# A change to a kernel

A Trainium2 kernel in raw Bass. Each change is traced through the code before it is run; then its result is given, and at the end why.

## The inputs

From the reference program:

~~~python
D_MODEL = 1024
BATCH = 1
SEQ = 512
DEPTH = 1
DEC_BATCH = 1
DEC_SEQ = 32
PAST_LEN = 256
CHUNK = 64
N_META = 16
D_CONV = D_MODEL
CONV_K = 31
N_HEADS = 16
HEAD_DIM = D_MODEL // N_HEADS
D_ATTN = N_HEADS * HEAD_DIM
D_FF = 4 * D_MODEL
Q_BLOCK = 128
EPS = 1e-6
ATTN_SCALE = HEAD_DIM ** -0.5
OFF_Q = 2 * D_CONV
OFF_K = OFF_Q + D_ATTN
OFF_V = OFF_K + D_ATTN
OFF_G = OFF_V + D_ATTN
D_IN = OFF_G + 2 * D_MODEL
kernel_name = "stickbreak_conformer_hybrid_step"
_drawn_inputs = setup_inputs
def setup_inputs(seed: int = 0) -> dict:
    key = jax.random.key(seed)
    ks = jax.random.split(key, 20)
    nrm = jax.random.normal
    f32 = jnp.float32
    return {
        "x_prompt": nrm(ks[0], (BATCH, SEQ, D_MODEL), f32),
        "x_sample": nrm(ks[1], (DEC_BATCH, DEC_SEQ, D_MODEL), f32),
        "cache_k": nrm(ks[2], (DEPTH, DEC_BATCH, PAST_LEN, N_HEADS, HEAD_DIM), f32),
        "cache_v": nrm(ks[3], (DEPTH, DEC_BATCH, PAST_LEN, N_HEADS, HEAD_DIM), f32),
        "cache_conv": 0.5 * nrm(ks[4], (DEPTH, DEC_BATCH, CONV_K - 1, D_CONV), f32),
        "meta": nrm(ks[5], (N_META, D_MODEL), f32),
        "g_mix": 1.0 + 0.1 * nrm(ks[6], (DEPTH, D_MODEL), f32),
        "w_in": nrm(ks[7], (DEPTH, D_MODEL, D_IN), f32) * D_MODEL ** -0.5,
        "w_dw": nrm(ks[8], (DEPTH, CONV_K, D_CONV), f32) * CONV_K ** -0.5,
        "b_dw": 0.02 * nrm(ks[9], (DEPTH, D_CONV), f32),
        "g_ln_conv": 1.0 + 0.1 * nrm(ks[10], (DEPTH, D_CONV), f32),
        "b_ln_conv": 0.02 * nrm(ks[11], (DEPTH, D_CONV), f32),
        "w_pw2": nrm(ks[12], (DEPTH, D_CONV, D_MODEL), f32) * D_CONV ** -0.5,
        "w_out": nrm(ks[13], (DEPTH, D_MODEL, D_MODEL), f32) * D_MODEL ** -0.5,
        "g_mlp": 1.0 + 0.1 * nrm(ks[14], (DEPTH, D_MODEL), f32),
        "w_up": nrm(ks[15], (DEPTH, D_MODEL, D_FF), f32) * D_MODEL ** -0.5,
        "w_down": nrm(ks[16], (DEPTH, D_FF, D_MODEL), f32) * D_FF ** -0.5,
        "g_final": 1.0 + 0.1 * nrm(ks[17], (D_MODEL,), f32),
    }
def setup_inputs(seed=0):
    import zlib
    import numpy as np
    out = dict(_drawn_inputs(seed))
    spreads = {}
    factors = {'b_dw': 4.637, 'b_ln_conv': 8.0}
    for name, (base, spread) in spreads.items():
        noise = np.random.default_rng([zlib.crc32(name.encode()), seed]).standard_normal(out[name].shape)
        drawn = base * np.exp(spread * noise) if base else spread * noise
        out[name] = __import__('jax').numpy.asarray(drawn.astype(out[name].dtype))
    for name, factor in factors.items():
        out[name] = (out[name] * factor).astype(out[name].dtype)
    return out
~~~

## The kernel

This version passes the check below. Parts that the changes do not touch are left out, as marked.

~~~python
from contextlib import ExitStack
import concourse.bass as bass
from concourse import mybir
P = 128
ACT = mybir.ActivationFunctionType
ALU = mybir.AluOpType
F32 = mybir.dt.float32
F32R = mybir.dt.float32r
BF16 = mybir.dt.bfloat16
D = 1024
KC = D // P
HEADS, HD = 16, 64
# ... lines 13 to 21 left out
KEYS = 5 * P
# ... lines 23 to 29 left out
T_Q, T_K, T_KC, T_V, T_VT, T_A, T_B, T_G = range(8)
# ... lines 31 to 44 left out
BACK = ((2 * P, P), (3 * P, P), (0, P), (P, P), (SEQ, DEC))
LAST_GROUP = N_GROUPS - 1
def build(nc, x_prompt, x_sample, cache_k, cache_v, cache_conv, meta, g_mix, w_in, w_dw, b_dw,
# ... lines 48 to 65 left out
    with ExitStack() as ctx:
        def sb(name, shape, dt=F32, where=ctx):
            return where.enter_context(nc.sbuf_tensor(name, shape, dt))
        def sem(name):
            return ctx.enter_context(nc.semaphore(name))
# ... lines 71 to 100 left out
        LOWER, UPPER = slice(0, P // 2), slice(P // 2, P)
# ... lines 102 to 104 left out
        sums, sums_both = ring_end(w_raw)[LOWER], ring_end(w_hi)
# ... lines 106 to 117 left out
        vT = sb("vT", [P, KEYS], where=loop)
# ... lines 119 to 148 left out
        q_twice = sb("q_twice", [P, 2, OUTTOK], F32R, where=loop)
        loop.close()
        post = ExitStack()
        gate_c = sb("gate_c", [P, KC, OUTTOK], where=post)
        part = sb("part", [P, 2, OUTTOK], where=post)
        rows_back = ExitStack()
        y_tok = sb("y_tok", [P, 5, D], where=rows_back)
        rows_back.close()
        s_hi = sb("s_hi", [P, KC, OUTTOK], F32R, where=post)
        s_lo = sb("s_lo", [P, KC, OUTTOK], F32R, where=post)
        post.close()
        mid.close()
        dense = ctx.enter_context(nc.psum_tensor("dense", [P, 2, 2, 512], F32))
        z = ctx.enter_context(nc.psum_tensor("z", [P, 4, 512], F32))
        pv = z[:, 3]
        rstd_x = z[:, 2:4].rearrange("p a c -> p (a c)")[:, 0:TOK]
        x_loaded = [sem(f"x_loaded{t}") for t in range(X_TILES)]
        rows_loaded = sem("rows_loaded")
        raw_loop = [sem(f"raw_loop{n}") for n in range(LOOP_UNITS)]
        raw_post = [sem(f"raw_post{n}") for n in range(4)]
        ck_loaded, cv_loaded = sem("ck_loaded"), sem("cv_loaded")
        hi_done = sem("hi_done")
        lo_done = [sem(f"lo_done{n}") for n in range(RING)]
        lo_first = [sem(f"lo_first{n}") for n in range(RING_LOOP)]
        lo_post = sem("lo_post")
        tile_done = sem("tile_done")
        emptied = [sem("emptied0"), sem("emptied1")]
        consts, mats = sem("consts"), sem("mats")
        rows_turned, rows_kept = sem("rows_turned"), sem("rows_kept")
        sq_done, root_done, diag_done, spread = (sem(n) for n in ("sq_done", "root_done", "diag_done", "spread"))
        fold_step, fold_done = sem("fold_step"), sem("fold_done")
        sums_step, sums_done, sumshi_done = sem("sums_step"), sem("sums_done"), sem("sumshi_done")
        eps_set, mean_kept = sem("eps_set"), sem("mean_kept")
        ln_step, rstd_done = sem("ln_step"), sem("rstd_done")
        n32_done, nhi_done, r_ready = sem("n32_done"), sem("nhi_done"), sem("r_ready")
        cur_done = sem("cur_done")
        qhi_done, khi_done = sem("qhi_done"), sem("khi_done")
        q_doubled = sem("q_doubled")
        a_kept, gb_abs, gb_exp, gb_ln, gb_log, gb_done = (sem(n) for n in ("a_kept", "gb_abs", "gb_exp", "gb_ln", "gb_log", "gb_done"))
        ga_abs, ga_exp, ga_ln, ga_log, ga_done = (sem(n) for n in ("ga_abs", "ga_exp", "ga_ln", "ga_log", "ga_done"))
        glu_done, tap_done, y_done = sem("glu_done"), sem("tap_done"), sem("y_done")
        q_kept, ckT_kept, k_kept, v_kept = sem("q_kept"), sem("ckT_kept"), sem("k_kept"), sem("v_kept")
# ... lines 191 to 196 stand in the diff
        sumy_done, mean_done, centred, ysq_done, ssum_done = (sem(n) for n in ("sumy_done", "mean_done", "centred", "ysq_done", "ssum_done"))
        var_done, u_done, silu_done, s_ready = (sem(n) for n in ("var_done", "u_done", "silu_done", "s_ready"))
        m_done, mhi_done, m_ready = (sem(n) for n in ("m_done", "mhi_done", "m_ready"))
        x2sq_done, x2sum_done, ss2_done = (sem(n) for n in ("x2sq_done", "x2sum_done", "ss2_done"))
        h2_ready, u32_done, uhi_done, u_ready = (sem(n) for n in ("h2_ready", "u32_done", "uhi_done", "u_ready"))
        fin_done = sem("fin_done")
        xg_done, turned, half_kept = sem("xg_done"), sem("turned"), sem("half_kept")
        parts_kept, xg_ahead, xg_last = sem("parts_kept"), sem("xg_ahead"), sem("xg_last")
        y_by_dve, y_by_act, y_out = sem("y_by_dve"), sem("y_by_act"), sem("y_out")
        zeroed = sem("zeroed")
        def tile(i, t):
            return X_TILES + LOOP_TILES * i + t
        LOOP_USES = N_LOOP // RING_LOOP - 1
        def lows_of_loop(i, u):
            return 16 * ((LOOP_UNITS // RING_LOOP) * i + u // RING_LOOP)
        LAST_LANDED = [16 * (LOOP_USES + 1)] * RING_LOOP + [16]
        def lows_of_post(g, n):
            return 4 * g + n + 1 - RING
        UNIT_TILE = (T_Q, T_K, T_V, T_A, T_B, T_G)
        def emptied_at(g, n):
            return X_EMPTIED[n % 2] + 2 * g + n // 2 + 1
        def psum2(slot, half):
            return dense[:, slot, :, 0:half]
        def cols2(ap, half):
            return ap.rearrange("p (h c) -> p h c", c=half)
        def bank(n, rows, cols):
            return pv[rows, cols] if n == 3 else z[rows, n, cols]
        xg7 = gate_c[:, 0, :]
        def part_out(n, p):
            return dense[:, n % 2, n // 2, 0:PARTS[p][1]]
        def part_cols(p):
            return slice(PARTS[p][0], PARTS[p][0] + PARTS[p][1])
        block = ctx.enter_context(nc.Block())
        @block.sync
        def _(sync):
            for t, dst, src in ((4, x_tok[0:META, 4, :], xp[4 * P - META:SEQ]), (4, x_tok[META:META + DEC, 4, :], xs),
                                (0, x_tok[0:META, 0, :], meta), (0, x_tok[META:P, 0, :], xp[0:P - META]),
                                (1, x_tok[:, 1, :], xp[P - META:2 * P - META]), (2, x_tok[:, 2, :], xp[2 * P - META:3 * P - META]),
                                (3, x_tok[:, 3, :], xp[3 * P - META:4 * P - META])):
                sync.dma_start(dst, src).then_inc(x_loaded[t], 16)
            for n, v in enumerate((g_mix, b_dw, g_ln_conv, b_ln_conv, g_mlp)):
                sync.dma_start(vec_rows[n * KC:(n + 1) * KC, :], v[0].rearrange("(k p) -> k p", p=P)).then_inc(rows_loaded, 16)
            sync.dma_start(vec_rows[5 * KC:, :], g_final.rearrange("(k p) -> k p", p=P)).then_inc(rows_loaded, 16)
            for a, b in ((0, 16), (16, PAD)):
                sync.dma_start(cw_rows[a:b, :], cache_conv[0, 0, a:b]).then_inc(rows_loaded, 16)
            for a, b in ((0, 16), (16, TAPS)):
                sync.dma_start(cw_rows[PAD + a:PAD + b, :], w_dw[0, a:b]).then_inc(rows_loaded, 16)
            BASE = [2 * KC, 3 * KC, 4 * KC, 0, KC, 6 * KC]
            def loads(i, first):
                for u in range(LOOP_UNITS):
                    if not first:
                        sync.wait_ge(lo_done[u % RING_LOOP], lows_of_loop(i, u) - 16)
                    elif u >= RING_LOOP:
                        sync.wait_ge(lo_first[u % RING_LOOP], LOW_PARTS)
                    sync.dma_start(w_raw[:, u % RING_LOOP], win_v[:, :, bass.ds(BASE[u] + i, 1), :].rearrange("p k n c -> p k (n c)")).then_inc(raw_loop[u], 16)
                    if u == 0:
                        if not first:
                            sync.wait_ge(ckT_kept, i)
                        sync.dma_start(ck_tok[:], ck_v[:, :, bass.ds(i, 1), :].rearrange("p t n c -> p t (n c)")).then_inc(ck_loaded, 16)
                    if u == 5:
                        if not first:
                            sync.wait_ge(pv_done, i)
                        sync.dma_start(cv_tok[:], cv_v[:, :, bass.ds(i, 1), :].rearrange("p t n c -> p t (n c)")).then_inc(cv_loaded, 16)
            loads(0, True)
            with sync.Fori(1, KC) as i:
                loads(i, False)
            for n in range(4):
# ... lines 264 to 270 stand in the diff
                    sync.wait_ge(lo_post, lows_of_post(g - 1, n))
                    sync.dma_start(w_raw[:, n], view(n)).then_inc(raw_post[n], 16)
            for n in range(4):
                sync.wait_ge(lo_done[n], LAST_LANDED[n])
                sync.dma_start(w_raw[:, n], win_v[:, :, 5 * KC + 4 + n, :]).then_inc(raw_post[n], 16)
            for first_group, view in ((2, wpw_v), (4, wout_v)):
                with sync.Fori(0, 2) as j:
                    load_group(first_group + j, lambda n: view[:, :, bass.ds(4 * j + n, 1), :].rearrange("p k n c -> p k (n c)"))
            with sync.Fori(0, 2) as rr:
                with sync.Fori(0, 4) as j:
                    load_group(6 + 8 * rr + j, lambda n: wup_v[:, :, bass.ds(16 * rr + 4 * j + n, 1), :].rearrange("p k n c -> p k (n c)"))
                for half in range(2):
                    with sync.Fori(0, 2) as j:
                        load_group(10 + 2 * half + 8 * rr + j, lambda n: wdown_v[:, bass.ds(2 * rr + half, 1), :, bass.ds(4 * j + n, 1), :].rearrange("p r k n c -> p (r k) (n c)"))
            HALVES = (slice(0, D // 2), slice(D // 2, D))
            def row_tile(t, cols):
                first, rows = BACK[t]
                sync.dma_start(y_prompt[0, first:first + rows, cols], y_tok[0:rows, t, cols]).then_inc(y_out, 16)
            sync.wait_ge(y_by_dve, 2)
            row_tile(0, slice(0, D))
            sync.wait_ge(y_by_act, 2)
            row_tile(1, slice(0, D))
            sync.wait_ge(y_by_dve, 4)
            sync.dma_start(y_sample[0], y_tok[0:DEC, 4, :]).then_inc(y_out, 16)
            sync.wait_ge(y_by_act, 3)
            row_tile(3, HALVES[1])
            sync.wait_ge(y_by_dve, 5)
            row_tile(2, HALVES[1])
            sync.wait_ge(y_by_dve, 6)
            row_tile(2, HALVES[0])
            sync.wait_ge(y_out, 16 * 7)
        @block.gpsimd
        def _(pool):
            pool.memset(ident[:], 0.0).then_inc(consts, 1)
            pool.memset(ones[:], 1.0).then_inc(consts, 1)
            pool.memset(neg_diag[:], 0.0).then_inc(consts, 1)
            pool.memset(neg_last[:], 0.0).then_inc(consts, 1)
            pool.memset(mat_f[:], -1.0).then_inc(consts, 1)
            pool.memset(kT[:, TOK + META:KEYS], 0.0).then_inc(zeroed, 1)
            pool.memset(vT[:, TOK + META:KEYS], 0.0).then_inc(zeroed, 1)
            pool.memset(conv_in[:, 0:PAD], 0.0).then_inc(zeroed, 1)
            pool.memset(sum_y[:], 0.0).then_inc(zeroed, 1)
            done = 5
# ... lines 314 to 340 left out
            for s in range(RING_LOOP):
                pool.wait_ge(hi_done, s + 1)
                for part_ in range(LOW_PARTS):
                    ks = slice(part_ * KC // LOW_PARTS, (part_ + 1) * KC // LOW_PARTS)
                    pool.tensor_tensor(w_lo[:, s, ks], w_raw[:, s, ks], w_hi[:, s, ks].bitcast(F32), ALU.subtract).then_inc(lo_first[s], 1)
# ... lines 346 to 349 left out
            def low_post(g, n):
                pool.wait_ge(hi_done, N_LOOP + RING * g + n + 1)
                pool.tensor_tensor(w_lo[:, n], w_raw[:, n], w_hi[:, n].bitcast(F32), ALU.subtract).then_inc(lo_post, 1)
# ... lines 353 to 356 left out
        def _(pe):
# ... lines 358 to 365 left out
            def dense_unit(wslot, slot, m_hi, m_lo, c0, half, chunk_ready=None, out=None):
                for k in range(KC):
                    if chunk_ready is not None:
                        pe.wait_ge(chunk_ready[0], chunk_ready[1] + k)
                    mm = passes(wslot, dense[:, slot] if out is None else out, m_hi, m_lo, c0, half, k)
# ... lines 371 to 377 left out
            for j, t in enumerate(X_ORDER):
# ... lines 379 to 382 left out
                for k in range(KC):
                    mm = nc.tensor.transpose(dense[:, j % 2, k // 4, (k % 4) * P:(k % 4) * P + n], x_tok[0:n, t, k * P:(k + 1) * P], ident[0:n, 0:n])
# ... lines 385 to 393 left out
                mm = nc.tensor.matmul(rstd_x[:, t * P:t * P + n], ones[0:n, :], diag[0:n, t, 0:n], start=(t in (0, 4)), stop=True, skip_group_check=True)
            mm.then_inc(spread, 1)
            pe.wait_ge(rows_kept, 2)
            for _ in range(WARM_UP // 2):
                nc.tensor.matmul(z[:, 0, 0:P], ones[:], ones[:], start=True, stop=True)
            pe.wait_ge(mats, 5)
            def scores(i, hh, first=False):
                if first and hh == 0:
                    pe.wait_ge(v_kept, 1)
                if hh == 0:
                    pe.wait_ge(ckT_kept, i + 1)
                    pe.wait_ge(q_kept, i + 1)
                    pe.wait_ge(k_kept, i + 1)
                    pe.wait_ge(q_doubled, i + 1)
                def score(bank, off, keys, q0, q1):
                    return nc.tensor.matmul(z[:, bank, off:off + q1 - q0], keys, q_end[:, hh, q0 - SEQ + META:q1 - SEQ + META], start=False, stop=False, skip_group_check=True)
                def score_split(bank, off, j, q0):
                    for qp in (q_twice, q_low):
                        mm = nc.tensor.matmul(z[:, bank, off:off + SEQ - q0], k_both[:, hh, j * P:(j + 1) * P], qp[:, hh, q0:SEQ], start=False, stop=False, skip_group_check=True)
                    return mm
                def mask(bank, off, m, start=False):
                    nc.tensor.matmul(z[:, bank, off:off + m.shape[1]], ident_b[:], m, start=start, stop=False, skip_group_check=True)
                def masks_1():
                    mask(*KT[1][0:2], neg_diag[:], start=True)
                    mask(*LAST, neg_last[:])
                early = hh == 1 or first
                mask(0, 0, neg_diag[:, META:P], start=True)
                mask(*KT[2][0:2], neg_diag[:], start=True)
                mask(*KT[3][0:2], neg_diag[:])
                if early:
                    masks_1()
                score(*S_CACHE0, ckT[:, 0:P], SEQ, OUTTOK)
                score(*S_CACHE1, ckT[:, P:2 * P], SEQ, OUTTOK)
                score_split(0, 0, 0, 0).then_inc(z_scored, 1)
                for j in (2, 3):
                    bank, off, _, q0 = KT[j]
                    mm = score_split(bank, off, j, q0)
                mm.then_inc(z_scored, 1)
                if not early:
                    pe.wait_ge(mix_s_done, i)
                    masks_1()
                bank, off, _, q0 = KT[1]
# ... lines 436 to 442 stand in the diff
                    return mm
                def own(m, dst, n, src):
                    return add(m, dst, n, (sp_hi, sp_lo), (slice(None), src[0], slice(src[1], src[1] + n)))
                def summed(m, dst, n, src):
                    return add(m, dst, n, (sums_both,), (slice(None), src))
                n1, n2, n3 = (KT[j][2] for j in (1, 2, 3))
                own(tri, (0, 0), SEQ, (0, 0))
# ... lines 450 to 455 stand in the diff
                for part_ in (sp_hi, sp_lo):
                    twice = part_[:, LAST[0], LAST[1]:LAST[1] + N_LAST].unsqueeze(1).broadcast_to([P, 2, N_LAST])
                    nc.tensor.matmul(both, own_all[:], twice, start=False, stop=False, skip_group_check=True)
                summed(negones, (0, SEQ - n1), n1, S1)
                summed(negones, (1, n1 - n2), n2, S2).then_inc(cum_done, 1)
            def values(i, first=False):
                both = [(slice(hh * HD, (hh + 1) * HD), heads2[hh]) for hh in range(2)]
                pe.wait_ge(vtok_kept, i + 1)
                pe.wait_ge(cv_loaded, 16 * (i + 1))
                if not first:
                    pe.wait_ge(mix_done, i)
                pe.wait_ge(prob_done, 3 * (2 * i + 1) + 3)
                for n, (bank, off, cols, q0) in enumerate(KT):
                    for r, prob in both:
                        nc.tensor.matmul(pv[r, q0:SEQ], v_tok[:, n, r], prob[:, bank, off:off + cols], start=(n == 0), stop=False, skip_group_check=True)
                for r, prob in both:
                    nc.tensor.matmul(pv[r, SEQ - META:SEQ], v_tok[:, 4, r], prob[:, LAST[0], LAST[1]:LAST[1] + META], start=False, stop=True, skip_group_check=True)
                for n, ((bank, off), v) in enumerate(((S_CACHE0, cv_tok[:, 0]), (S_CACHE1, cv_tok[:, 1]), (S_OWN, v_tok[:, 4]))):
                    for r, prob in both:
                        mm = nc.tensor.matmul(z[r, 1, S_PV:S_PV + DEC], v[:, r], prob[:, bank, off:off + DEC], start=(n == 0), stop=(n == 2), skip_group_check=True)
                mm.then_inc(pv_done, 1)
            def turn_back(src, slot):
                for t in range(5):
                    mm = nc.tensor.transpose(dense[:, slot, t // 4, (t % 4) * P:(t % 4 + 1) * P], src[:, t * P:(t + 1) * P], ident[:])
                return mm
            def keys_back(i, slot):
                pe.wait_ge(glu_done, i + 1)
                turn_back(kT, slot)
                return nc.tensor.transpose(dense[0:92, slot, 1, P:2 * P], conv_in[:, CTX_CACHE - PAD:CTX_S + DEC], ident[:])
            def cache_keys(i, out):
                pe.wait_ge(ck_loaded, 16 * (i + 1))
                for t in range(2):
                    mm = nc.tensor.transpose(out[:, t * P:(t + 1) * P], ck_tok[:, t, :], ident[:])
                return mm
            def turn(i, prev=None):
                first = prev is None
                def unit(u, slot, out_only=False, out=None):
                    if first and u < RING_LOOP:
                        pe.wait_ge(lo_first[u], LOW_PARTS)
                    else:
                        pe.wait_ge(lo_done[u % RING_LOOP], lows_of_loop(i, u))
                    dense_unit(u % RING_LOOP, slot, r_hi, r_lo, META if out_only else 0, HALFO if out_only else HALF, out=out)
                if first:
                    for u in range(2):
                        claim(u, X_EMPTIED[u])
                    for k in range(KC):
                        pe.wait_ge(r_ready, k + 1)
                        if k % (KC // LOW_PARTS) == 0:
                            pe.wait_ge(lo_first[0], k * LOW_PARTS // KC + 1)
                        last_q = passes(0, dense[:, 0], r_hi, r_lo, META, HALFO, k)
                        if k == KC - 1:
                            last_q.then_inc(tile_done, 1)
                        if k % (KC // LOW_PARTS) == 0:
                            pe.wait_ge(lo_first[1], k * LOW_PARTS // KC + 1)
                        last_k = passes(1, dense[:, 1], r_hi, r_lo, 0, HALF, k)
                    last_k.then_inc(tile_done, 1)
                else:
                    pe.wait_ge(gb_log, i)
                    unit(0, 0, True)
                    pe.wait_ge(ga_log, i)
                    unit(1, 1)
                if first:
                    cache_keys(i, pv).then_inc(tile_done, 1)
                    unit(2, None, out=z[:, 0:2])
                else:
                    pe.wait_ge(q_kept, i + 1)
# ... lines 522 to 533 stand in the diff
                pe.wait_ge(vtok_kept, i + 1)
                unit(4, 0)
                cumulate(2 * i)
                pe.wait_ge(a_kept, i + 1)
                unit(5, 1, True)
                pe.wait_ge(prob_done, 6 * i + 3)
                scores(i, 1)
            turn(0)
            with pe.Fori(0, KC - 1) as before:
                turn(before + 1, before)
            def unit(g, n, m_hi, m_lo, ready=None):
                pe.wait_ge(lo_post, lows_of_post(g, n))
                claim(n % 2, X_EMPTIED[n % 2] + 2 * g + n // 2)
                dense_unit(n, n % 2, m_hi, m_lo, 0, HALFO, ready)
            def group(g, m_hi, m_lo, ready=None):
                for n in range(4):
                    unit(g, n, m_hi, m_lo, ready)
            def gate_conv(f):
                if f < RING:
                    pe.wait_ge(lo_done[f], LAST_LANDED[f])
                else:
                    pe.wait_ge(lo_post, lows_of_post(f // RING, f % RING))
                if f >= 3:
                    claim(f % 2, X_EMPTIED[f % 2] + f // 2)
                dense_unit(f % RING, f % 2, r_hi, r_lo, META, HALFO)
            pe.wait_ge(gb_log, KC)
            gate_conv(0)
            pe.wait_ge(ga_log, KC)
            gate_conv(1)
            claim(0, X_EMPTIED[0] + 1)
            keys_back(KC - 1, 0).then_inc(tile_done, 1)
            cumulate(2 * KC - 1)
            pe.wait_ge(ktok_kept, KC)
            gate_conv(2)
            values(KC - 1)
            gate_conv(3)
            pe.wait_ge(sumy_done, KC)
            pe.wait_ge(mix_s_done, KC)
            for h in range(2):
                mm = nc.tensor.matmul(z[:, h, 0:HALFO], ones[:], sum_y[:, h * HALFO:(h + 1) * HALFO], start=True, stop=True)
            mm.then_inc(mean_done, 1)
            for f in (4, 5):
                gate_conv(f)
# ... lines 577 to 587 left out
            unit(6, 0, s_hi, s_lo, (h2_ready, 1))
# ... lines 589 to 592 left out
            for n in range(1, 4):
                unit(6, n, s_hi, s_lo)
            def back(f, tiles):
                for t, b in tiles:
                    first, rows = BACK[t]
                    src = xg7[:, first:first + rows] if f == KC - 1 else xT[:, f, META + first:META + first + rows]
# ... lines 599 to 606 left out
            def square_sums(src, cols, tiles, start, stop):
                for n, t in enumerate(tiles):
                    first, rows = BACK[t]
                    mm = nc.tensor.matmul(cols[0:rows, n:n + 1], n32[:, src, first:first + rows], ones[:, 0:1], start=(start and n == 0), stop=stop, skip_group_check=True)
                return mm
            for rr in range(2):
# ... lines 613 to 619 left out
                else:
                    for f in range(4):
                        unit(20, f, *u_parts[1], (u_ready, 3 * KC + 1) if f == 0 else None)
# ... lines 623 to 671 left out
            sums_b = dense[0:P, 0, 0, 0:2]
# ... lines 673 to 682 left out
        def _(act):
# ... lines 684 to 730 left out
            def softplus_logs(head, hh, between=None):
                ez = heads2[hh]
                def a(n):
                    b, c = BANKS[n], BANK_COLS[BANKS[n]]
                    act.wait_ge(z_scored, 3 * head + n + 1)
                    nc.scalar.activation(ez[:, b, 0:c], z[:, b, 0:c], ACT.Abs).then_inc(abs_done, 1)
                def e(n):
                    b, c = BANKS[n], BANK_COLS[BANKS[n]]
                    act.wait_ge(abs_done, 3 * head + n + 1)
                    nc.scalar.activation(ez[:, b, 0:c], ez[:, b, 0:c], ACT.Exp, scale=-1.0).then_inc(exp_done, 1)
                def l(n):
                    b, c = BANKS[n], BANK_COLS[BANKS[n]]
                    act.wait_ge(exp_done, 3 * head + n + 1)
                    nc.scalar.activation(ez[:, b, 0:c], ez[:, b, 0:c], ACT.Ln, bias=1.0).then_inc(log_done, 1)
                def h(n):
                    b, c = BANKS[n], BANK_COLS[BANKS[n]]
                    if b == S_OWN[0]:
                        act.wait_ge(fold_done, head + 1)
                    else:
                        act.wait_ge(sp_done, 3 * head + n + 1)
                    nc.scalar.activation(sp_hi[:, b, 0:c], ez[:, b, 0:c], ACT.Copy).then_inc(sphi_done, 1)
                def hs(_):
                    act.wait_ge(sums_done, head + 1)
                    nc.scalar.activation(sums_both[LOWER], sums, ACT.Copy).then_inc(sumshi_done, 1)
# ... lines 755 to 758 left out
            def probabilities(head, hh):
                prob = heads2[hh]
                act.wait_ge(cum_done, head + 1)
# ... lines 762 to 769 left out
            def unturn(tile_n, dst, slot):
                act.wait_ge(tile_done, tile_n)
                nc.scalar.activation(dst[:, 0:4, :].rearrange("p t c -> p (t c)"), dense[:, slot, 0, :], ACT.Copy)
                return nc.scalar.activation(dst[:, 4, :], dense[:, slot, 1, 0:P], ACT.Copy)
# ... lines 774 to 778 left out
            def keys_kept(i, tile_n, slot):
                act.wait_ge(kv_out, 16 * (8 * i + 3))
                unturn(tile_n, k_tok, slot)
                nc.scalar.activation(glu_tok[:], dense[0:92, slot, 1, P:2 * P], ACT.Copy).then_inc(ktok_kept, 1)
            def keys_out(i):
                act.wait_ge(ktok_kept, i + 1)
# ... lines 785 to 787 left out
            def turn(i, prev=None):
                first = prev is None
# ... lines 790 to 793 left out
                for hh, r in enumerate(HEAD_ROWS):
                    nc.scalar.activation(q_end[r, hh, :], dense[r, 0, 1, HALFO - META - DEC:HALFO], ACT.Copy, scale=HD ** -0.5)
                for hh, r in enumerate(HEAD_ROWS):
                    nc.scalar.activation(cols2(q_twice[r, hh, :], HALFO), dense[r, 0, :, 0:HALFO], ACT.Copy, scale=HD ** -0.5).then_inc(qhi_done, 1)
                act.wait_ge(tile_done, tile(i, T_K) + 1)
                for hh, r in enumerate(HEAD_ROWS):
                    nc.scalar.activation(cols2(k_both[r, hh, :], HALF), dense[r, 1, :, 0:HALF], ACT.Copy).then_inc(khi_done, 1)
                act.wait_ge(tile_done, tile(i, T_KC) + 1)
                nc.scalar.activation(ckT[:], pv[:, 0:2 * P] if first else dense[:, 0, 1, 2 * P:4 * P], ACT.Copy).then_inc(ckT_kept, 1)
                if not first:
# ... lines 804 to 811 left out
                if not first:
                    keys_out(prev)
                high_ahead(5)
                def values_out():
                    if not first:
# ... lines 817 to 889 left out
            def post(first, last, body):
                with act.Fori(first, last) as g:
                    post_group(g, lambda n: body(g, 4 * (g - first) + n, n))
# ... lines 893 to 986 left out
            row_scales(dense[0:P, 0, 0, 0:2], ((P, slice(2, 4)),), 1)
# ... lines 988 to 993 left out
        def _(dve):
# ... lines 995 to 998 left out
            for j, t in enumerate(X_ORDER):
                n = P if t < 4 else META + DEC
                dve.wait_ge(tile_done, j + 1)
                nc.vector.tensor_copy(xT[:, :, t * P:t * P + n], dense[:, j % 2].rearrange("p h (k c) -> p (h k) c", c=P)[:, :, 0:n]).then_inc(emptied[j % 2], 1)
# ... lines 1003 to 1008 left out
            def normalise():
                for k in range(KC + 1):
# ... lines 1011 to 1014 left out
                    if k >= 1:
                        dve.wait_ge(nhi_done, k)
                        nc.vector.tensor_tensor(r_lo[:, k - 1, :], n32[:, (k - 1) % 2, :], r_hi[:, k - 1, :].bitcast(F32), ALU.subtract).then_inc(r_ready, 1)
# ... lines 1018 to 1038 left out
            def attn_gate(i):
                dve.wait_ge(ga_ln, i + 1)
                nc.vector.scalar_tensor_tensor(cols2(gate_a[:], HALFO), psum2(1, HALFO), 0.0, cols2(gate_a[:], HALFO), ALU.min, ALU.subtract).then_inc(ga_log, 1)
# ... lines 1042 to 1044 left out
                nc.vector.scalar_tensor_tensor(y_cur[:, 0:SEQ], acc[:, 0, 0:SEQ], bdw_cur[:, 0:1], acc[:, 1, 0:SEQ], ALU.add, ALU.add)
                nc.vector.scalar_tensor_tensor(y_cur[:, SEQ:], acc[:, 0, CONV_COLS - DEC:], bdw_cur[:, 0:1], acc[:, 1, CONV_COLS - DEC:], ALU.add, ALU.add).then_inc(y_done, 1)
                dve.wait_ge(y_done, i + 1)
                nc.vector.tensor_tensor(sum_y[:], sum_y[:], y_cur, ALU.add).then_inc(sumy_done, 1)
            CONV = [range(a, b) for a, b in ((0, 8), (8, 11), (11, 12), (12, 21), (21, 24), (24, 28), (28, 29), (29, TAPS))]
            def turn(i, prev=None):
                first = prev is None
                def conv_before(n):
                    if not first:
                        conv(prev, CONV[n])
                def softplus_sum(head, n, hh):
                    sp = heads2[hh]
                    b, c = BANKS[n], BANK_COLS[BANKS[n]]
                    dve.wait_ge(log_done, 3 * head + n + 1)
                    nc.vector.scalar_tensor_tensor(sp[:, b, 0:c], z[:, b, 0:c], 0.0, sp[:, b, 0:c], ALU.max, ALU.add).then_inc(sp_done, 1)
                def softplus_low(head, n, hh):
                    sp = heads2[hh]
                    b, c = BANKS[n], BANK_COLS[BANKS[n]]
                    dve.wait_ge(sphi_done, 3 * head + n + 1)
                    nc.vector.tensor_tensor(sp_lo[:, b, 0:c], sp[:, b, 0:c], sp_hi[:, b, 0:c].bitcast(F32), ALU.subtract).then_inc(splo_done, 1)
                n1, n2, n3 = (KT[j][2] for j in (1, 2, 3))
                o3 = KT[3][1]
                def tile_sums(head, hh):
                    sp = heads2[hh]
                    dve.wait_ge(sp_done, 3 * head + 3)
                    b0, o0 = S_CACHE0
                    b1, o1 = S_CACHE1
                    folded = sp[UPPER, S_OWN[0], S_OWN[1]:S_OWN[1] + DEC]
                    nc.vector.tensor_tensor(folded, sp[LOWER, b0, o0:o0 + DEC], sp[LOWER, b1, o1:o1 + DEC], ALU.add)
                    nc.vector.tensor_tensor(cache_half[UPPER], sp[UPPER, b0, o0:o0 + DEC], sp[UPPER, b1, o1:o1 + DEC], ALU.add).then_inc(fold_step, 1)
                    dve.wait_ge(fold_step, head + 1)
                    nc.vector.tensor_tensor(folded, folded, cache_half[UPPER], ALU.add).then_inc(fold_done, 1)
                    nc.vector.tensor_tensor(sums[:, S2], sp[LOWER, 2, 0:n2], sp[UPPER, 2, 0:n2], ALU.add)
                    nc.vector.tensor_tensor(sums[:, S3], sp[LOWER, 2, o3:o3 + n3 + DEC], sp[UPPER, 2, o3:o3 + n3 + DEC], ALU.add)
                    nc.vector.tensor_tensor(sums[:, S1], sp[LOWER, 1, 0:n1], sp[UPPER, 1, 0:n1], ALU.add).then_inc(sums_step, 1)
                    dve.wait_ge(sums_step, 3 * head + 1)
                    last = sums[:, S2.stop - META:S2.stop]
                    nc.vector.tensor_tensor(last, last, sp[LOWER, 1, LAST[1]:LAST[1] + META], ALU.add).then_inc(sums_step, 1)
                    dve.wait_ge(sums_step, 3 * head + 2)
                    ends = sums[:, S2.stop - n3:S2.stop]
                    nc.vector.tensor_tensor(ends, ends, sums[:, S3.start:S3.start + n3], ALU.add).then_inc(sums_step, 1)
                    dve.wait_ge(sums_step, 3 * head + 3)
                    ends = sums[:, S1.stop - n2:S1.stop]
# ... lines 1088 to 1094 stand in the diff
                    nc.vector.tensor_copy(dst[:, TOK:TOK + META], src[:, 0, 0:META]).then_inc(kept, 1)
                for hh, r in enumerate(HEAD_ROWS):
# ... lines 1097 to 1102 stand in the diff
                    nc.vector.tensor_tensor(cols2(k_both[other, hh, :], HALF), dense[r, 1, :, 0:HALF], cols2(k_both[r, hh, :].bitcast(F32), HALF), ALU.subtract)
                dve.wait_ge(tile_done, tile(i, T_KC) + 1)
# ... lines 1105 to 1111 stand in the diff
                conv_before(5)
                for n in range(3):
                    softplus_sum(2 * i, n, 0)
                    if n == 0:
                        conv_before(6)
                tile_sums(2 * i, 0)
                for n in range(3):
                    softplus_low(2 * i, n, 0)
                sums_low(2 * i)
                conv_before(7)
                if not first:
                    conv_end(prev)
                n = bass.ds(i, 1)
                nc.vector.tensor_copy(cw_cur[:], cw[:, n, :].rearrange("p n c -> p (n c)"))
                nc.vector.tensor_copy(bdw_cur[:], vecs[:, bass.ds(B_DW * KC + i, 1)])
                nc.vector.tensor_copy(conv_in[:, CTX_CACHE:CTX_S], cw[:, n, 0:PAD].rearrange("p n c -> p (n c)")).then_inc(cur_done, 1)
                dve.wait_ge(gb_ln, i + 1)
                nc.vector.scalar_tensor_tensor(cols2(gate_b[:], HALF), psum2(0, HALF), 0.0, cols2(gate_b[:], HALF), ALU.min, ALU.subtract).then_inc(gb_log, 1)
                dve.wait_ge(gb_done, i + 1)
                nc.vector.tensor_tensor(conv_in[:, PAD:CTX_CACHE], a_sb[:, 0:META + SEQ], gate_b[:, 0:META + SEQ], ALU.mult)
                nc.vector.tensor_tensor(conv_in[:, CTX_S:], a_sb[:, META + SEQ:], gate_b[:, META + SEQ:], ALU.mult).then_inc(glu_done, 1)
                dve.wait_ge(glu_done, i + 1)
                dve.wait_ge(cur_done, i + 1)
                conv(i, CONV[0])
                attn_gate(i)
                conv(i, CONV[1])
                for n in range(3):
                    softplus_sum(2 * i + 1, n, 1)
# ... lines 1140 to 1149 stand in the diff
            gate_mix(KC - 1)
            nc.vector.memset(sum_sq[:], 0.0).then_inc(mean_kept, 1)
            dve.wait_ge(mean_done, 1)
            nc.vector.tensor_scalar(cols2(rstd[:, 0:OUTTOK], HALFO), z[:, 0:2, 0:HALFO], 1.0 / D, None, ALU.mult).then_inc(mean_kept, 1)
            dve.wait_ge(mean_kept, 2)
            for k in range(KC + 1):
                if k < KC:
                    nc.vector.tensor_tensor(yconv[:, k, :], yconv[:, k, :], rstd[:, 0:OUTTOK], ALU.subtract).then_inc(centred, 1)
                if k >= 1:
                    dve.wait_ge(ysq_done, k)
                    if k >= 2:
                        dve.wait_ge(ssum_done, k - 1)
                    nc.vector.tensor_tensor(sum_sq[:], sum_sq[:], part[:, (k - 1) % 2, :], ALU.add).then_inc(ssum_done, 1)
            dve.wait_ge(rstd_done, 1)
            for k in range(KC + 1):
                if k < KC:
                    nc.vector.scalar_tensor_tensor(yconv[:, k, :], yconv[:, k, :], vec(G_LN, k), rstd[:, 0:OUTTOK], ALU.mult, ALU.mult).then_inc(u_done, 1)
                if k >= 1:
                    dve.wait_ge(nhi_done, KC + k)
                    nc.vector.tensor_tensor(s_lo[:, k - 1, :], n32[:, (k - 1) % 2, 0:OUTTOK], s_hi[:, k - 1, :].bitcast(F32), ALU.subtract).then_inc(s_ready, 1)
            with dve.Fori(2, 4) as g:
                for n in range(4):
                    f = 4 * (g - 2) + n
                    fs = bass.ds(f, 1)
                    flat = "p n c -> p (n c)"
                    dve.wait_ge(tile_done, FIRST_POST + 4 * g + n + 1)
                    if n == 0:
                        dve.wait_ge(gates_done, 4)
                    nc.vector.tensor_tensor(cols2(part[:, n % 2, :], HALFO), psum2(n % 2, HALFO), cols2(gate_c[:, fs, :].rearrange(flat), HALFO), ALU.mult)\
                        .then_inc(emptied[n % 2], 1)
                    dve.wait_ge(emptied[n % 2], emptied_at(g, n))
                    nc.vector.tensor_tensor(n32[:, n % 2, 0:OUTTOK], part[:, n % 2, :], mixed[:, fs, :].rearrange(flat), ALU.add).then_inc(m_done, 1)
                    dve.wait_ge(mhi_done, f + 1)
                    nc.vector.tensor_tensor(r_lo[:, fs, 0:OUTTOK].rearrange(flat), n32[:, n % 2, 0:OUTTOK], r_hi[:, fs, 0:OUTTOK].rearrange(flat).bitcast(F32), ALU.subtract)\
                        .then_inc(m_ready, 1)
            def residual(tile_n, slot, x_cur):
                dve.wait_ge(tile_done, tile_n)
                nc.vector.tensor_tensor(cols2(x_cur, HALFO), psum2(slot, HALFO), cols2(x_cur, HALFO), ALU.add).then_inc(emptied[slot], 1)
            def add_square(count):
                dve.wait_ge(x2sq_done, count)
                nc.vector.tensor_tensor(n32[:, 1, 0:OUTTOK], n32[:, 1, 0:OUTTOK], n32[:, 0, 0:OUTTOK], ALU.add).then_inc(x2sum_done, 1)
            dve.wait_ge(m_ready, KC)
            nc.vector.memset(n32[:, 1, :], 0.0).then_inc(mean_kept, 1)
            dve.wait_ge(mean_kept, 3)
            with dve.Fori(4, 6) as g:
                for n in range(4):
# ... lines 1196 to 1200 left out
                    nc.vector.scalar_tensor_tensor(s_lo[:, fs, :].rearrange("p n c -> p (n c)"), x_cur, vecs[:, bass.ds(G_MLP * KC + f, 1)],
                                                   s_hi[:, fs, :].rearrange("p n c -> p (n c)").bitcast(F32), ALU.mult, ALU.subtract).then_inc(h2_ready, 1)
                    add_square(f + 1)
            def up(g, g0, n, half):
# ... lines 1205 to 1213 left out
                nc.vector.tensor_tensor(lo[:, fs, 0:OUTTOK].rearrange("p n c -> p (n c)"), n32[:, n % 2, 0:OUTTOK],
                                        hi[:, fs, 0:OUTTOK].rearrange("p n c -> p (n c)").bitcast(F32), ALU.subtract).then_inc(u_ready, 1)
# ... lines 1216 to 1290 left out
_OUTS = [(1, SEQ, D), (1, DEC, D), (1, 1, META + SEQ, HEADS, HD), (1, 1, META + SEQ, HEADS, HD), (1, 1, PAD, D),
         (1, 1, DEC, HEADS, HD), (1, 1, DEC, HEADS, HD), (1, 1, PAD, D)]
# ... lines 1293 to 1307 left out
~~~

## The check

Each version is built for the chip and then run in the instruction-level simulator with its race detector on. The run must end, and the outputs must be finite and agree with the reference within bounds. A version can fail by a data race, a semaphore race, a deadlock, NaN or inf, wrong values, a read of memory that it has not written, or a refusal by the build. The simulator fills memory that was never written with NaN and refuses most reads of bytes that still belong to an earlier tile.

## Change 1, to the kernel above

~~~diff
--- before.py
+++ after.py
@@ -191,6 +191,7 @@
         vtok_kept, ktok_kept, glutok_kept = sem("vtok_kept"), sem("ktok_kept"), sem("glutok_kept")
         z_scored, abs_done, exp_done, log_done = sem("z_scored"), sem("abs_done"), sem("exp_done"), sem("log_done")
         sp_done, sphi_done, splo_done = sem("sp_done"), sem("sphi_done"), sem("splo_done")
+        sumslo_done = sem("sumslo_done")
         cum_done, prob_done, pv_done = sem("cum_done"), sem("prob_done"), sem("pv_done")
         mix_s_done, mix_done, gates_done = sem("mix_s_done"), sem("mix_done"), sem("gates_done")
         kv_out = sem("kv_out")
@@ -264,7 +265,7 @@
                 if n < RING_LOOP:
                     sync.wait_ge(lo_done[n], 16 * LOOP_USES)
                 if n == RING_LOOP:
-                    sync.wait_ge(splo_done, 4 * HEADS)
+                    sync.wait_ge(sumslo_done, HEADS)
                 sync.dma_start(w_raw[:, n], win_v[:, :, 5 * KC + n, :]).then_inc(raw_loop[n] if n < RING_LOOP else raw_post[n], 16)
             def load_group(g, view):
                 for n in range(4):
@@ -436,7 +437,7 @@
                 score_split(bank, off, 1, q0)
                 score(*LAST, kT[:, 4 * P:5 * P], SEQ - META, OUTTOK).then_inc(z_scored, 1)
             def cumulate(head):
-                pe.wait_ge(splo_done, 4 * head + 4)
+                pe.wait_ge(splo_done, 3 * head + 3)
                 def add(m, dst, n, parts, src):
                     for part_ in parts:
                         mm = nc.tensor.matmul(z[:, dst[0], dst[1]:dst[1] + n], m[:], part_[src], start=False, stop=False, skip_group_check=True)
@@ -450,6 +451,7 @@
                 own(tri, (2, 0), BANK_COLS[2], (2, 0))
                 own(tri, (1, 0), n1, (1, 0))
                 own(own_own, LAST, N_LAST, LAST)
+                pe.wait_ge(sumslo_done, head + 1)
                 summed(negones, (2, n2 - n3), n3 + DEC, S3)
                 apart = S_CACHE1[1] - S_CACHE0[1]
                 both = z[:, 2, BANK_COLS[2] - 2 * apart:BANK_COLS[2]].rearrange("p (a c) -> p a c", c=apart)[:, :, apart - N_LAST:apart]
@@ -522,12 +524,10 @@
                     keys_back(prev, 0)
                     cache_keys(i, dense[:, 0, 1, 2 * P:4 * P]).then_inc(tile_done, 1)
                     cumulate(2 * i - 1)
-                    pe.wait_ge(k_kept, i + 1)
-                    unit(2, 1)
+                    pe.wait_ge(ktok_kept, i)
+                    unit(2, 0)
                     values(prev)
                 scores(i, 0, first)
-                if not first:
-                    pe.wait_ge(ktok_kept, i)
                 pe.wait_ge(v_kept, i + 1)
                 turn_back(vT, 0).then_inc(tile_done, 1)
                 unit(3, 1)
@@ -1088,7 +1088,7 @@
                     nc.vector.tensor_tensor(ends, ends, sums[:, S2], ALU.add).then_inc(sums_done, 1)
                 def sums_low(head):
                     dve.wait_ge(sumshi_done, head + 1)
-                    nc.vector.tensor_tensor(sums_both[UPPER], sums, sums_both[LOWER].bitcast(F32), ALU.subtract).then_inc(splo_done, 1)
+                    nc.vector.tensor_tensor(sums_both[UPPER], sums, sums_both[LOWER].bitcast(F32), ALU.subtract).then_inc(sumslo_done, 1)
                 def keep_keys(t, src, dst, kept):
                     dve.wait_ge(tile_done, tile(i, t) + 1)
                     nc.vector.tensor_copy(cols2(dst[:, 0:TOK], HALF), src[:, :, 0:HALF])
@@ -1097,6 +1097,8 @@
                     dve.wait_ge(qhi_done, 2 * i + 1 + hh)
                     mm = nc.vector.scalar_tensor_tensor(cols2(q_low[r, hh, :], HALFO), dense[r, 0, :, 0:HALFO], HD ** -0.5, cols2(q_twice[r, hh, :].bitcast(F32), HALFO), ALU.mult, ALU.subtract)
                 mm.then_inc(q_kept, 1)
+                if not first:
+                    sums_low(2 * i - 1)
                 conv_before(2)
                 for hh, (r, other) in enumerate(zip(HEAD_ROWS, reversed(HEAD_ROWS))):
                     dve.wait_ge(khi_done, 2 * i + 1 + hh)
@@ -1105,7 +1107,7 @@
                 nc.vector.tensor_copy(cols2(kT[:, 0:TOK], HALF), psum2(1, HALF))
                 nc.vector.tensor_copy(kT[:, TOK:TOK + META], dense[:, 1, 0, 0:META]).then_inc(k_kept, 1)
                 conv_before(3)
-                keep_keys(T_V, z[:, 0:2] if first else dense[:, 1], vT, v_kept)
+                keep_keys(T_V, z[:, 0:2] if first else dense[:, 0], vT, v_kept)
                 conv_before(4)
                 if not first:
                     gate_mix(prev)
@@ -1140,10 +1142,11 @@
                 tile_sums(2 * i + 1, 1)
                 for n in range(3):
                     softplus_low(2 * i + 1, n, 1)
-                sums_low(2 * i + 1)
             turn(0)
             with dve.Fori(0, KC - 1) as before:
                 turn(before + 1, before)
+            dve.wait_ge(sumshi_done, 2 * KC)
+            nc.vector.tensor_tensor(sums_both[UPPER], sums, sums_both[LOWER].bitcast(F32), ALU.subtract).then_inc(sumslo_done, 1)
             for taps in CONV[2:]:
                 conv(KC - 1, taps)
             conv_end(KC - 1)
~~~

### Trace

1. The diff in order.
 - New semaphore `sumslo_done`.
 - Sync: the load of `w_raw[:, 3]` after the loop waits `sumslo_done >= HEADS` in place of `splo_done >= 4 * HEADS`.
 - `cumulate`: the first wait becomes `splo_done >= 3*head+3`; `sumslo_done >= head+1` is added before the first `summed`.
 - PE turn, not first: the `k_kept` wait goes, `ktok_kept >= i` moves ahead of unit 2, and unit 2 writes `dense` slot 0 instead of slot 1. The later `ktok_kept` wait goes.
 - `sums_low` increments `sumslo_done`.
 - DVE turn: `sums_low(2*i-1)` now runs after `q_kept`; it leaves the end of the turn before, and a copy of it stands after the loop.
 - `keep_keys(T_V, ...)` reads `dense[:, 0]`.

2. Semaphore counts. `softplus_low` increments `splo_done` three times per head, for 48 over 16 heads. `sums_low` increments `sumslo_done` once per head.
 - Turn 0: `sums_low(0)` gives 1.
 - Turn 1: `sums_low(1)` gives 2, then `sums_low(2)` gives 3.
 - Turn 7: heads 13 and 14 give 14 and 15. The instruction after the loop gives 16 = HEADS.
 Cumulate(0) needs 3 and 1; cumulate(1) needs 6 and 2; cumulate(15) needs 48 and 16. All are reachable. Only DVE increments either semaphore, so each threshold has one meaning. The printed waits on `splo_done` are all converted; the left-out lines cannot be checked for another.

3. Can the early part of `cumulate` overwrite scores still being read? `own` accumulates into `z` once `splo_done` is 3*head+3. `softplus_low` follows all three `softplus_sum` on DVE's FIFO, and those are the DVE readers of `z`. Each waited `log_done`, which follows `exp_done` and `abs_done`, so ACT's Abs reads are finished too. The operands `sp_hi` and `sp_lo` are complete: `softplus_low` waits `sphi_done`, and the bank of S_OWN waits `fold_done` before its high copy. No use of `sums_both` comes before the new wait. This closes.

4. Does the late `sums_low(2*i-1)` find its inputs intact? It reads `sums` and `sums_both[LOWER]`. The next writer of `sums` is `tile_sums(2*i)`, later on the same DVE queue. The next writer of `sums_both[LOWER]` is ACT's `hs` of head 2i, which waits `sums_done >= 2i+1`, incremented by that later `tile_sums`. Both come after the read: `tile_sums(2*i)` itself first waits `sp_done >= 3*head+3`, whose increments for head 2i come from `softplus_sum`, which DVE issues after `sums_low(2*i-1)`. Its producer is covered by `sumshi_done >= 2i`.

5. Does its write to `sums_both[UPPER]` meet PE still reading head 2i-2? The printed order has PE run cumulate(2i-2) and then wait `prob_done >= 6*(i-1)+3` before the odd-head scores of that turn. `prob_done` follows `cum_done` in `probabilities`. Head 2i-1 has no `z_scored` before those scores, so its `sumshi_done` is later than that cumulate. For head 2i, `scores(i, 0)` stands after cumulate(2i-1) on PE, so the same chain holds.

6. Is there a cycle through the delayed operation? PE reaches cumulate(2i-1) after `q_kept >= i+1`. DVE increments `q_kept` and goes straight to `sums_low`, which needs only `hs` on ACT. In the old order DVE stood at this wait before doing any of turn i, so `hs` cannot depend on DVE work of turn i. It also cannot depend on cumulate(2i-1), which used to wait for it. No cycle comes from here. After the loop, cumulate(15) follows `gate_conv(0)` and `gate_conv(1)`, whose ring slots are 0 and 1; slot 3's load waits for 16 but PE uses it only in `gate_conv(3)`.

7. The slot 0 overwrite. TOK is 4*128+48 = 560, so HALF is 280. Unit 2 writes `dense[:, 0, 0:2, 0:280]`. Earlier contents in turn i:
 - Q, with readers done by `q_kept >= i+1`.
 - `keys_back`: bank 0 columns 0:512, bank 1 columns 0:128, and the convolution rows in 128:256. ACT's `keys_kept` reads them and increments `ktok_kept` on its final copy, for value i in turn i.
 - `cache_keys`: bank 1 columns 256:512.
 Unit 2 overlaps that last range in 256:280, and PE no longer has passed `ckT_kept` at this point (it stands in `scores`, later). Is that a race? ACT issues the copy into `ckT` before the left-out block of lines 804 to 811, and `keys_out(prev)` stands after it and waits `ktok_kept`. So `keys_kept(prev)` lies after the `ckT` copy and before `keys_out`. The Trainium skill's PSUM page gives ScalarE a strict FIFO queue, so the later increment covers the `ckT` read as it covers the first two copies inside `keys_kept`.

8. Could the advanced `ktok_kept` wait hang? Now unit 2, `values(prev)` and `scores(i, 0)` follow it. Its producer needs tile T_KC, already signalled, and `kv_out >= 16*(8*prev+3)`, from output DMAs. `probabilities(2i-1)`, if ahead of it on ACT, needs cumulate(2i-1), which PE issues first. The printed `high_ahead(5)`, whose weight slot 2 is unit 2's own, stands after `keys_out`, so it cannot block the copy. The exact contents of lines 804 to 811 are left out; nothing printed puts a need for V, the values or the new scores there.

9. The V reader and the next writers. Tile order stays Q, K, KC, V, and `keep_keys` waits tile T_V. In turn 1 it reads slot 0 on both banks, 280 columns each, matching unit 2. In turn 0 it still reads `z[:, 0:2]`, matching `out=z[:, 0:2]`. PE then waits `v_kept >= i+1` before `turn_back(vT, 0)`, so the slot is read out first, and no ACT read of slot 0 remains then. In turn 0 the removed `ktok_kept` wait was already absent.

10. Slot 1 without the removed `k_kept` wait. K stays there until `unit(3, 1)`. PE passes `k_kept >= i+1` in `scores` and `v_kept` after it; ACT's reads for `k_both` precede DVE's K work through `khi_done`. Unit 3 therefore has no reader in its way. `values(prev)` uses `v_tok`, `cv_tok` and probabilities, none of which `k_kept` guarded.

11. The ring end after the loop. `sumslo_done` = 16 comes after the last DVE read of `sums`, and `hs` of head 15 finished before it. The DMA into `w_raw[:, 3]` meets no remaining reader. The post-loop instruction has the same operands as `sums_low`, legal SBUF operands with `sums_both` already in use under that name.

12. No fault follows from the printed lines. The riskiest access is unit 2's write over columns 256:280 of bank 1 in slot 0, closed by `ktok_kept` on ACT's FIFO behind the `ckT` copy. What remains uncertain is the left-out ACT block and any unseen wait on `splo_done`. The forecast is a pass.

Verdict before the run: it passes the check (chance of passing: 88 in 100).

### Result

The version passed the check. It also gave the right result on a Trainium2 chip.

## Why change 1 passed

A near version deadlocked:

~~~text
DeadlockException: Deadlock detected!
simulate(): machine quiescent with 10 timeline(s) still parked — deadlock:
  The program has branches, so an instruction said to be still to come may never run.
  Core 0: SP is stuck at I-156 (DMACopy, kernel.py:269): splo_done (Sem181) is 48 and must be >= 64. Everything found on this core that adds to it has run; DVE I-6171 (TensorTensor, kernel.py:1064) is the last in program order.
  Core 0: DVE is stuck at I-6227 (TensorScalarPtr, kernel.py:1156): mean_done (Sem191) is 0 and must be >= 1. PE I-1848 (Matmult, kernel.py:573) would add 1, but comes 51 instructions after I-1796, where PE is stuck.
[cut]
~~~

From that version to this one:

~~~diff
--- before.py
+++ after.py
@@ -266,5 +266,5 @@
                     sync.wait_ge(lo_done[n], 16 * LOOP_USES)
                 if n == RING_LOOP:
-                    sync.wait_ge(splo_done, 4 * HEADS)
+                    sync.wait_ge(sumslo_done, HEADS)
                 sync.dma_start(w_raw[:, n], win_v[:, :, 5 * KC + n, :]).then_inc(raw_loop[n] if n < RING_LOOP else raw_post[n], 16)
             def load_group(g, view):
~~~

The place that broke in the near version is the count after the loop. `softplus_low` gives `splo_done` three increments per head, so sixteen heads give 48. The change moves the fourth, from `sums_low`, to `sumslo_done`, one per head and 16 in all.

The near version kept `sync.wait_ge(splo_done, 4 * HEADS)`, which needs 64. Its message says SP stands there at 48 and that every found increment has run. The load of `w_raw[:, 3]` therefore never starts. PE is likely held in `gate_conv(3)`, which needs that slot, and DVE in turn waits for `mean_done` behind PE. Here `sync.wait_ge(sumslo_done, HEADS)` asks for 16. The copy of `sums_low` after the DVE loop supplies the sixteenth, and DVE's FIFO puts it behind all `softplus_low` work. The rule, from code and message, is that a threshold must not exceed what the increments left on its semaphore can reach.

The other risk is unit 2 in `dense` slot 0. `ktok_kept >= i` now precedes it. `keys_kept` reads tile T_KC, signalled only after `q_kept`, and `keys_out(prev)` needs `ktok_kept`, so it must sit behind the `ckT` copy on ACT. ACT's queue is strict FIFO by the PSUM page, so both reads are over.

The trace in hindsight. The forecast was right. Step 2 decided it: 48 and 16, with both printed waits converted; step 11 tied the 16 to the load of `w_raw[:, 3]`.

Step 7 has one false phrase: "PE no longer has passed `ckT_kept` at this point". Before the change `unit(2, 1)` also preceded `scores`, so PE had not passed it there either; what is new is that unit 2 writes slot 0. The closing by `ktok_kept` stands.

Steps 7 and 8 rested on the left-out ACT lines; for step 7 the printed waits force the position of `keys_kept`. Step 11 did not treat PE's reads of `sums_both` in `w_hi` before that slot is refilled; the deciding ACT lines are left out. The result settles step 12's doubts about an unseen `splo_done` wait and a hang at the earlier `ktok_kept`.

To carry over. When one producer's increments move to a new semaphore, recount the old semaphore's final total and check every wait on it, including those on another engine after the loop.
